# A change to a kernel

A Trainium2 kernel in Tile. Each change is traced through the code before it is run; then its result is given, and at the end why.

## The inputs

From the reference program:

~~~python
D_MODEL = 2048
BATCH = 1
SEQ = 512
DEPTH = 2
D_FOURIER = D_MODEL // 2
FOURIER_GROUPS = 8
FOURIER_GROUP_DIM = D_FOURIER // FOURIER_GROUPS
V_HEAD_DIM = 128
D_ATTN = D_MODEL // 2
N_HEADS = D_ATTN // V_HEAD_DIM
QK_NOPE_DIM = 128
QK_ROPE_DIM = 64
QK_HEAD_DIM = QK_NOPE_DIM + QK_ROPE_DIM
Q_LORA_RANK = D_MODEL // 4
KV_LORA_RANK = D_MODEL // 8
D_MIX = D_FOURIER + D_ATTN
IN_SPLITS = (D_FOURIER, D_FOURIER, Q_LORA_RANK, KV_LORA_RANK, QK_ROPE_DIM, D_ATTN)
D_IN = sum(IN_SPLITS)
ROPE_THETA = 10000.0
Q_BLOCK = 128
NORM_EPS = 1e-6
DEEPNORM_ALPHA = (2 * DEPTH) ** 0.25
DEEPNORM_BETA = (8 * DEPTH) ** -0.25
kernel_name = "hybrid_fnet_mla_deepnorm_adaln"
_drawn_inputs = setup_inputs
def setup_inputs(seed: int = 0) -> dict:
    key = jax.random.key(seed)
    ks = jax.random.split(key, 16)
    f32 = jnp.float32
    x = jax.random.normal(ks[0], (BATCH, SEQ, D_MODEL), f32)
    c = jax.random.normal(ks[1], (BATCH, D_MODEL), f32)
    offs = jax.random.randint(ks[2], (BATCH, 1), 0, SEQ, dtype=jnp.int32)
    positions = (jnp.arange(SEQ, dtype=jnp.int32)[None, :] + offs).astype(jnp.int32)
    w_ada = jax.random.normal(ks[3], (DEPTH, D_MODEL, 3 * D_MODEL), f32) * D_MODEL ** -0.5
    b_ada = 0.02 * jax.random.normal(ks[4], (DEPTH, 3 * D_MODEL), f32)
    w_in = jax.random.normal(ks[5], (DEPTH, D_MODEL, D_IN), f32) * D_MODEL ** -0.5
    q_norm = 1.0 + 0.02 * jax.random.normal(ks[6], (DEPTH, Q_LORA_RANK), f32)
    w_q_b = jax.random.normal(ks[7], (DEPTH, Q_LORA_RANK, N_HEADS * QK_HEAD_DIM), f32) * Q_LORA_RANK ** -0.5
    kv_norm = 1.0 + 0.02 * jax.random.normal(ks[8], (DEPTH, KV_LORA_RANK), f32)
    w_kv_b = jax.random.normal(ks[9], (DEPTH, KV_LORA_RANK, N_HEADS * (QK_NOPE_DIM + V_HEAD_DIM)), f32) * KV_LORA_RANK ** -0.5
    w_fmix = jax.random.normal(ks[10], (DEPTH, FOURIER_GROUPS, FOURIER_GROUP_DIM, FOURIER_GROUP_DIM), f32) * FOURIER_GROUP_DIM ** -0.5
    w_out = jax.random.normal(ks[11], (DEPTH, D_MIX, D_MODEL), f32) * (D_MIX ** -0.5 * DEEPNORM_BETA)
    ln_g = 1.0 + 0.02 * jax.random.normal(ks[12], (DEPTH, D_MODEL), f32)
    ln_b = 0.02 * jax.random.normal(ks[13], (DEPTH, D_MODEL), f32)
    return {"x": x, "c": c, "positions": positions, "w_ada": w_ada, "b_ada": b_ada,
            "w_in": w_in, "q_norm": q_norm, "w_q_b": w_q_b, "kv_norm": kv_norm,
            "w_kv_b": w_kv_b, "w_fmix": w_fmix, "w_out": w_out, "ln_g": ln_g, "ln_b": ln_b}
def setup_inputs(seed=0):
    import zlib
    import numpy as np
    out = dict(_drawn_inputs(seed))
    spreads = {}
    factors = {'b_ada': 7.037, 'q_norm': 8.0, 'w_q_b': 4.681, 'kv_norm': 8.0}
    for name, (base, spread) in spreads.items():
        noise = np.random.default_rng([zlib.crc32(name.encode()), seed]).standard_normal(out[name].shape)
        drawn = base * np.exp(spread * noise) if base else spread * noise
        out[name] = __import__('jax').numpy.asarray(drawn.astype(out[name].dtype))
    for name, factor in factors.items():
        out[name] = (out[name] * factor).astype(out[name].dtype)
    return out
~~~

## The kernel

This version passes the check below. Parts that the changes do not touch are left out, as marked.

~~~python
import math
from contextlib import ExitStack
import concourse.bass as bass
import concourse.tile as tile
from concourse import mybir
from concourse.masks import make_identity
from concourse._compat import with_exitstack
F32 = mybir.dt.float32
F32R = mybir.dt.float32r
I32 = mybir.dt.int32
AF = mybir.ActivationFunctionType
ALU = mybir.AluOpType
AX = mybir.AxisListType
PSUM = bass.MemoryType.PSUM
DRAM = bass.MemoryType.DRAM
P = 128
S = 512
D = 2048
NT = S // P
NK = D // P
H = 8
G = 8
DEPTH = 2
DIN = 3904
U0, Z0, CQ0, CKV0, ZA0 = 0, 1024, 2048, 2560, 2880
# ... lines 26 to 33 left out
class Unit:
    def __init__(self, load, conv):
        self.load_fn, self.conv_fn = load, conv
        self.raw = self.out = None
    def load(self):
        if self.raw is None:
            self.raw = self.load_fn()
    def conv(self):
        if self.out is None:
            self.load()
            self.out = self.conv_fn(self.raw)
class Stream:
# ... lines 46 to 51 stand in the diff
        self.start(1)
        self.pos += 1
        return self.units[self.pos - 1].out
    def start(self, extra=0):
        i, n = self.pos, len(self.units) if self.limit is None else self.limit
        for j in range(i, min(n, i + extra + self.ac)):
            self.units[j].conv()
        for j in range(i, min(n, i + extra + self.ar)):
            self.units[j].load()
@with_exitstack
def trunk_kernel(ctx: ExitStack, tc: tile.TileContext, x, c, positions, w_ada, b_ada, w_in, q_norm,
                 w_q_b, kv_norm, w_kv_b, w_fmix, w_out, ln_g, ln_b, dft, chan, invf, odds, out):
# ... lines 64 to 73 stand in the diff
    wrp = ctx.enter_context(tc.tile_pool(name="wrp", bufs=3))
    acp = ctx.enter_context(tc.tile_pool(name="acp", bufs=2))
    bp = ctx.enter_context(tc.tile_pool(name="bp", bufs=35))
    adp = ctx.enter_context(tc.tile_pool(name="adp", bufs=6))
    t2p = ctx.enter_context(tc.tile_pool(name="t2p", bufs=9))
    smp = ctx.enter_context(tc.tile_pool(name="smp", bufs=4))
    psa = ctx.enter_context(tc.tile_pool(name="psa", bufs=4, space=PSUM))
    psm = ctx.enter_context(tc.tile_pool(name="psm", bufs=4, space=PSUM))
    drp = ctx.enter_context(tc.tile_pool(name="drp", bufs=1, space=DRAM))
    uid = [0]
    def nm(s):
        uid[0] += 1
        return f"{s}{uid[0]}"
    def big(shape, dt=F32R):
        return bp.tile(shape, dt, tag="b", name=nm("b"))
    def wraw(shape):
        return wrp.tile(shape, F32, tag="wr", name=nm("wr"))
    def t2(shape, dt=F32):
        return t2p.tile(shape, dt, tag="t2", name=nm("t2"))
    def sm(n, tag):
        return smp.tile([P, n], F32, tag=tag, name=nm(tag), bufs=4 if tag in ('mx', 'ssum') else 2)
    def pa():
        return psa.tile([P, 512], F32, tag="pa", name=nm("pa"))
    def pm():
        return psm.tile([P, 512], F32, tag="pm", name=nm("pm"))
    def f(ap):
        return ap.bitcast(F32)
    def split(hi, lo, src):
        A.copy(hi, src)
        V.tensor_tensor(lo, src, f(hi), op=ALU.subtract)
    def mm3(o, lh, ll, rh, rl, first, last):
        PE.matmul(o, lh, rh, start=first, stop=False)
        PE.matmul(o, lh, rl, start=False, stop=False)
        PE.matmul(o, ll, rh, start=False, stop=last)
# ... lines 108 to 118 left out
    for tb in range(NT):
# ... lines 120 to 125 left out
    ident = const.tile([P, P], F32, name="ident")
    make_identity(nc, ident)
    odd = const.tile([1, 258], F32R, name="odd")
    GP.dma_start(odd, odds)
    identr = const.tile([P, P], F32R, name="identr")
    V.tensor_copy(identr, ident)
    mhalf = const.tile([P, 4], F32, name="mhalf")
    V.memset(mhalf, -0.5)
    cact = const.tile([P, NK], F32, name="cact")
    A.activation(cact, ct, AF.Silu)
    def rsqrt_eps(dst, src, n, tag, mul=1.0):
        t = sm(n, tag + "_v")
        V.tensor_scalar(t, src, mul, EPS, op0=ALU.mult, op1=ALU.add)
        GP.tensor_tensor(dst, t, mhalf[:, :n], op=ALU.pow)
    pv = pm()
    PE.transpose(out=pv[:, :108], in_=vec, identity=ident[:108, :108])
    vecT = const.tile([P, 108], F32, name="vecT")
    V.tensor_copy(vecT, pv[:, :108])
# ... lines 144 to 150 stand in the diff
        w, o = sum(n for _, n in pieces), 0
        if l == 0 and pieces[0][0] < SZ[0] * P:
            t = big([P, nr, w], F32)
        else:
            t = adp.tile([P, nr, w], F32, tag="ada", name=nm("ada"))
        for c0, n in pieces:
            (GP if l == 1 and c0 >= 32 * P else SP).dma_start(t[:, :, o:o + n],
                         w_ada[l].rearrange("(p r) c -> p r c", p=P)[:, r:r + nr, c0:c0 + n])
            o += n
        return t
    def ada_finish(l, red, c0, n, parts):
        m, b = (t.rearrange("p (a k) -> p a k", k=16)[:, c0 // 16:c0 // 16 + parts, c0 % 16:c0 % 16 + n]
                for t in (modT[l], vecT[:, 48 * l:48 * l + 48]))
# ... lines 164 to 173 left out
    def ada(l, pieces, cols, tiles=None):
# ... lines 175 to 177 left out
        acc = acp.tile([P, 1024], F32, tag="acc", name=nm("acc"))[:, :two * w].rearrange("p (a n) -> p a n", a=two)
# ... lines 179 to 209 left out
    def finish_late(steps=None):
        for e in list(late):
            if steps is not None:
                e[0] -= steps
            if steps is None or e[0] <= 0:
                late.remove(e)
                e[1]()
# ... lines 217 to 225 left out
        for k0, nk in STEPS[1:]:
# ... lines 227 to 229 left out
        for l, lo, hi in ((0, 32, 48), (1, 0, 32), (1, 32, 48)):
# ... lines 231 to 234 left out
    bg = background()
    stop = [False]
    credit = [0.0]
    def bg_step(n):
        finish_late(1)
        credit[0] += n
        while credit[0] >= 0.999:
            credit[0] -= 1.0
            if not stop[0]:
                stop[0] = next(bg, False)
# ... lines 245 to 247 left out
        rstd = sm(1, tag + "_rstd")
# ... lines 249 to 252 left out
    def normalise(t, sums=None):
        nmr, nmean = sm(1, 'nmr'), sm(1, 'nmean')
        if sums is not None:
            acc, rstd = sm(2, 'lnacc'), sm(1, 'ln_rstd')
            def junk():
                return adp.tile([P, 1024], F32, tag="ada", name=nm("junk"))
            V.tensor_scalar(nmean, sums[:, 0:1], sums[:, 1:2], -1.0 / D, op0=ALU.add, op1=ALU.mult)
            for j in range(2):
                A.activation(junk(), t[j], AF.Square, bias=nmean, accum_out=acc[:, j:j + 1])
            var = sm(1, 'var')
            V.tensor_scalar(var, acc[:, 0:1], acc[:, 1:2], None, op0=ALU.add)
            rsqrt_eps(rstd, var, 1, 'ln', 1.0 / D)
        else:
            stats = bns()
            for j in range(4):
                V.bn_stats(stats[:, j], t[j // 2][:, (j % 2) * 512:(j % 2) * 512 + 512])
            mv, rstd = ln_stats(stats, 'ln')
            V.tensor_scalar(nmean, mv[:, 0:1], -1.0, None, op0=ALU.mult)
        V.tensor_tensor(nmr, nmean, rstd, op=ALU.mult)
        for j in range(2):
            A.activation(t[j], t[j], AF.Identity, scale=rstd, bias=nmr)
    def transposed(xh, k):
        ps = pm()
        for tb in range(NT):
# ... lines 277 to 279 left out
    def make_h(l, src, k):
        t = t2([P, S])
        A.activation(t, src, AF.Identity, scale=modT[l][:, 16 + k:17 + k], bias=modT[l][:, k:k + 1])
        hk = big([P, 2, S])
        split(hk[:, 0], hk[:, 1], t)
        return hk
    for tb in range(NT):
        normalise(xt[tb])
    def dense(src, row0, col0, n, nr=2):
        def load():
            t = wraw([P, nr, n])
            SP.dma_start(t, src[row0:row0 + nr * P, col0:col0 + n].rearrange("(r p) c -> p r c", p=P))
            return t
        def conv(t):
            h, l = big([P, nr, n]), big([P, nr, n])
# ... lines 295 to 300 stand in the diff
        return vecT[:, 104 + 2 * l + i:105 + 2 * l + i]
    def scaled(hi, lo, src, g):
        A.activation(hi, src, AF.Copy, scale=g)
        V.scalar_tensor_tensor(out=lo, in0=src, scalar=g, in1=f(hi), op0=ALU.mult, op1=ALU.subtract)
    def wq_unit(l, h0, nh, off, n):
        def load():
            t = wraw([P, 4, nh, n])
            for k in range(4):
                SP.dma_start(t[:, k], w_q_b[l, k * P:(k + 1) * P, :].rearrange(
                    "p (h c) -> p h c", c=192)[:, h0:h0 + nh, off:off + n])
            return t.rearrange("p k h c -> p k (h c)")
        def conv(t):
            s = [big([P, 2, 2, nh * n]) for _ in range(2)]
            for k in range(4):
                scaled(s[k // 2][:, 0, k % 2], s[k // 2][:, 1, k % 2], t[:, k], gcol(l, k))
            return lambda a, k: s[k // 2][:, a, k % 2]
        return Unit(load, conv)
    def wkv_unit(l, h0):
        def load():
            t = wraw([P, 2, 512])
            SP.dma_start(t, w_kv_b[l, :, h0 * 256:h0 * 256 + 512].rearrange("(k p) c -> p k c", p=P))
            return t
        def conv(t):
            s = [big([P, 2, 512]) for _ in range(2)]
            for k in range(2):
                scaled(s[k][:, 0], s[k][:, 1], t[:, k], kcol(l, k))
            return lambda a, k: s[k][:, a].rearrange("p (h s c) -> p h s c", h=2, s=2)
        return Unit(load, conv)
    st = Stream(4, 2)
    ends = []
    CQ, CKV, UA, UB = (CQ0, 512), (CKV0, 320), (U0, 512), (U0 + 512, 512)
    ZF = [(Z0, 512), (Z0 + 512, 512)]
    ZA = [(ZA0, 512), (ZA0 + 512, 512)]
    FIRST = [UA, UB, CQ, CKV] + ZF + ZA
    LAST = [UA, CQ, CKV, UB] + ZF + ZA
    def add_groups(src, groups):
        for c0, n in groups:
            for k2 in range(8):
                st.add(dense(src, k2 * 256, c0, n))
    for l in range(DEPTH):
        if l == 0:
            for k0, nk in STEPS:
                for g in FIRST if k0 + nk < NK else LAST:
                    for i, (k, n) in enumerate(pairs(k0, nk)):
                        if k0 + nk == NK and g == ZA[1] and i in (0, 4 // RN0):
# ... lines 346 to 352 stand in the diff
                st.add(dense(w_in[l], k2 * 256, *ZA[1]))
        for h0 in range(0, H, 2):
            st.add(wkv_unit(l, h0))
            st.add(wq_unit(l, h0, 2, 0, 128))
        add_groups(w_out[l], [(c0, 512) for c0 in range(0, D, 512)])
        ends.append(len(st.units))
    def tm_half(banks, w, act, k0, n, first, last, tbs=range(NT)):
        wh, wl = w
        nr = wh.shape[1]
        for tb in tbs:
            ts = slice(tb * P, (tb + 1) * P)
            for i in range(nr):
                a = act[k0 + i]
                mm3(banks[tb][:, :n], a[:, 0, ts], a[:, 1, ts], wh[:, i], wl[:, i],
                    first and i == 0, last and i == nr - 1)
    def fm_half(banks, w, act, k0, first, last):
        wh, wl = w
        nr = wh.shape[1]
        for j in range(4):
            js = slice(j * P, (j + 1) * P)
            for i in range(nr):
                a = act[k0 + i]
                mm3(banks[j], wh[:, i, js], wl[:, i, js], a[:, 0], a[:, 1],
                    first and i == 0, last and i == nr - 1)
    def fourier_weights(l):
        cw, dt = [[None, None], [None, None]], []
        cc = big([P, 2, P], F32)
        GP.dma_start(cc, chan.rearrange("a p c -> p a c"))
        wf = big([P, G, P], F32)
        SP.dma_start(wf, w_fmix[l].rearrange("g m d -> m g d"))
        for hf in range(2):
            for a in range(2):
                ps = pm()
                PE.matmul(ps, cc[:, a], wf[:, hf * 4:hf * 4 + 4].rearrange("p g d -> p (g d)"),
                          start=True, stop=True)
                t = big([P, 2, 512])
                split(t[:, 0], t[:, 1], ps)
                cw[a][hf] = t
        for k in range(2):
            t = big([P, 2, S])
            for a in range(2):
# ... lines 394 to 399 stand in the diff
        sin_t = const.tile([P, NT, 32], F32, name="sin_t")
        cos_t = const.tile([P, NT, 32], F32, name="cos_t")
        ang = t2([P, NT, 32])
        V.tensor_tensor(ang, posf.unsqueeze(2).broadcast_to([P, NT, 32]),
                        invt.unsqueeze(1).broadcast_to([P, NT, 32]), op=ALU.mult)
        turns = t2([P, NT, 32])
        V.tensor_scalar(turns, ang, 1.0 / TWO_PI, MAGIC, op0=ALU.mult, op1=ALU.add)
        V.tensor_scalar(turns, turns, MAGIC, None, op0=ALU.subtract)
        for part_ in (C1, C2, C3):
            V.scalar_tensor_tensor(out=ang, in0=turns, scalar=-part_, in1=ang, op0=ALU.mult, op1=ALU.add)
        V.tensor_scalar(ang, ang, 3.1415925, -3.1415925, op0=ALU.min, op1=ALU.max)
        A.activation(sin_t, ang, AF.Sin)
        A.activation(cos_t, ang, AF.Sin, scale=0.5)
        V.tensor_tensor(cos_t, cos_t, cos_t, op=ALU.mult)
# ... lines 414 to 419 left out
                t = adp.tile([P, 2, S], F32, tag="ada", name=nm("xT"))
# ... lines 421 to 427 left out
    tiles0 = ada_tiles(0, pieces0)
    st.units[0].conv()
    st.units[1].load()
    make_xT(2, XE)
    for _ in ada(0, pieces0, cols0, tiles0):
        pass
    st.units[1].conv()
    finish_late()
    h = [None] * NK
    for k in range(SZ[0]):
# ... lines 438 to 489 stand in the diff
        yf = []
        def fourier(ug, u):
            for j in range(4):
                js = slice(j * P, (j + 1) * P)
                ps, pt = pm(), pm()
                for k in range(2):
                    mm3(ps[:, 0:258], u[k][:, 0, js], u[k][:, 1, js], dt[k][:, 0, 0:258], dt[k][:, 1, 0:258],
                        k == 0, False)
                for a in range(2):
                    PE.matmul(ps[:, 0:258], u[2][0:1, a, js], odd, start=False, stop=a == 1)
                for k in range(2):
                    mm3(pt[:, 0:256], u[2 + k][:, 0, js], u[2 + k][:, 1, js], dt[k][:, 0, 256:512],
                        dt[k][:, 1, 256:512], k == 0, k == 1)
                at = big([P, 2, S])
# ... lines 504 to 510 left out
                pp, pq = pm(), pm()
                mm3(pp[:, 0:258], cwt[:, 0, js], cwt[:, 1, js], at[:, 0, 0:258], at[:, 1, 0:258], True, True)
                mm3(pq[:, 0:256], swt[:, 0, js], swt[:, 1, js], at[:, 0, 256:512], at[:, 1, 256:512], True, True)
                ev = t2([P, 258])
                A.copy(ev, pp[:, 0:258])
                V.tensor_tensor(y[:, 1:256], ev[:, 1:256], pq[:, 1:256], op=ALU.subtract)
                V.tensor_tensor(y[:, 257:512], ev[:, 1:256], pq[:, 1:256], op=ALU.add)
                V.tensor_copy(y[:, 0:257:256], ev[:, 0:257:256])
                yield
        def folded(src):
            u = [None] * 4
            for k in range(2):
                b, e, o = t2([P, S]), t2([P, S]), t2([P, S])
                A.copy(b, src[k + 2])
                V.tensor_tensor(e, src[k], b, op=ALU.add)
                V.tensor_tensor(o, src[k], b, op=ALU.subtract)
                for i, v in ((k, e), (k + 2, o)):
# ... lines 528 to 535 stand in the diff
        def gate_f(zg, zs):
            for j in range(4):
                y = yf[zg * 2 + j // 2][:, j % 2]
                V.tensor_tensor(y, y, zs[j], op=ALU.mult)
        def silu(banks, dst=None):
            zs = [t2([P, S]) if dst is None else dst[j] for j in range(4)]
            for j in range(4):
                A.activation(zs[j], banks[j], AF.Silu)
            return zs
        def latent(src, n, nt):
            if l == 0:
# ... lines 547 to 563 stand in the diff
            for tb in range(NT):
                PE.transpose(out=ps[:, tb * P:(tb + 1) * P], in_=p[tb][:, k * P:(k + 1) * P], identity=ident)
            t = big([P, 2, S])
            split(t[:, 0], t[:, 1], ps)
            return t
        def rotary_key(p):
            kr = t2([P, NT, 64])
            krt = t2([P, NT, 32])
            for tb in range(NT):
                x1, x2 = p[tb][:, 256:288], p[tb][:, 288:320]
                V.tensor_tensor(kr[:, tb, 0:32], x1, cos_t[:, tb], op=ALU.mult)
                V.tensor_tensor(krt[:, tb], x2, sin_t[:, tb], op=ALU.mult)
                V.tensor_tensor(kr[:, tb, 0:32], kr[:, tb, 0:32], krt[:, tb], op=ALU.subtract)
                V.tensor_tensor(kr[:, tb, 32:64], x2, cos_t[:, tb], op=ALU.mult)
# ... lines 578 to 584 stand in the diff
        def transposed_key(kb):
            t = big([P, 2, S])
            for a in range(2):
                ps = pm()
                for tb in range(NT):
                    PE.transpose(out=ps[:, tb * P:(tb + 1) * P].bitcast(F32R),
                                 in_=kb[:, a, tb].rearrange("p d c -> p (d c)"), identity=identr)
                A.copy(t[:, a], ps)
            return t
        cq, ckv, krs = [], [], []
        def latent_q(src):
            p = latent(src, 512, 512)
            yield
            cq.extend(to_feat(p, k) for k in range(4))
        def latent_kv(src):
            p = latent(src, 256, 320)
            kb = rotary_key(p)
            yield
            ckv.extend(to_feat(p, k) for k in range(2))
            yield
            krs.append(transposed_key(kb))
        y = []
        qrs, vs, qs, ks = {}, {}, {}, {}
        def rotary_queries(n):
            pending = []
            for i, (hh, tb) in enumerate((hh, tb) for hh in range(0, H, 4) for tb in range(NT)):
# ... lines 611 to 619 left out
                ts = slice(tb * P, (tb + 1) * P)
# ... lines 621 to 726 left out
        def spill(zg, zs):
            for j in range(4):
                SP.dma_start(szd[zg * 4 + j], zs[j])
        if l == 0:
            for step, (k0, nk) in enumerate(STEPS):
# ... lines 732 to 764 left out
                if step == 0:
                    keep = [pa() for _ in range(NT)]
# ... lines 767 to 774 left out
                def pieces(gen, then=iter(())):
                    def run():
                        next(then, None)
                        for _ in range(2):
                            next(gen, None)
                    return run
                fa = fourier(0, folded(k_group(UA, keep)))
                pq = k_group(CQ, [pm() for _ in range(NT)])
                pkv = k_group(CKV, pas(), pieces(fa))
                lq = latent_q(pq)
                next(lq)
                ub = k_group(UB, pas(), pieces(fa, lq))
                drain(fa)
                lkv = latent_kv(pkv)
                next(lkv)
                fb = fourier(1, folded(ub))
                for i, g in enumerate(ZF):
                    zs = k_group(g, pas(), pieces(fb, lkv))
                    silu(zs, zs)
                    if i == 0:
                        gate_f(0, zs)
                drain(fb)
                gate_f(1, zs)
                rq = rotary_queries(RN0)
                for i, g in enumerate(ZA):
                    zs = k_group(g, pas(), runner(rq) if i else lambda: None)
                    silu(zs, zs)
                    spill(i, zs)
# ... lines 803 to 829 stand in the diff
            if i < len(todo):
                hd, qh = todo[i]
                if l == 0:
                    bg_step(AP)
                es[i] = scores(hd, qh)
                if qh == 1 and hd % 2 == 0 and hd + 2 < H:
                    project(hd + 2)
            if 0 <= i - PL < len(todo):
                pts[i - PL] = probs_T(es.pop(i - PL))
            if i < 4:
                for k in range(2 * i, 2 * i + 2):
                    t = big([P, 2, S])
# ... lines 842 to 845 left out
        st.limit = ends[l]
        rt = [[None, None] for _ in range(NT)]
# ... lines 848 to 854 left out
        def finish_rows(tb):
            mv, rstd = ln_stats(stats[tb], 'out')
            sums = sm(2, 'sums')
            ts = slice(tb * P, (tb + 1) * P)
            n = 512 if l == 1 and tb == NT - 1 else 1024
            for c0 in range(0, D, n):
                j, cs = c0 // 1024, slice(c0 % 1024, c0 % 1024 + n)
                t = rt[tb][j][:, cs]
                V.scalar_tensor_tensor(out=t, in0=t, scalar=mv[:, 0:1], in1=lgb[0][j][:, cs],
                                       op0=ALU.subtract, op1=ALU.mult)
                V.scalar_tensor_tensor(out=t, in0=t, scalar=rstd, in1=lgb[1][j][:, cs], op0=ALU.mult, op1=ALU.add,
                                       accum_out=sums[:, j:j + 1] if l == 0 else None)
                if l == 0:
                    GP.dma_start(xs[ts, c0:c0 + n], t)
# ... lines 869 to 879 stand in the diff
                    tm_half(banks, st.next(), y, k2 * 2, 512, k2 == 0, k2 == 7)
                    if g == 0:
                        tb, j = k2 // 2, k2 % 2
# ... lines 883 to 890 stand in the diff
                if l == 0:
                    while not stop[0]:
                        bg_step(1)
                    finish_late()
                banks = [pa() for _ in range(NT)]
                for k2 in range(KO):
                    tm_half(banks, st.next(), y, k2 * 2, 512, k2 == 0, False)
                ws = [st.next() for _ in range(KO, 8)]
                for i, src in enumerate((ln_g, ln_b)):
# ... lines 900 to 906 stand in the diff
                        mm3(banks[tb], y[k][:, 0, ts], y[k][:, 1, ts], wh[:, k % 2], wl[:, k % 2],
# ... lines 908 to 921 stand in the diff
def _shape_constants():
    import numpy as np
    n = np.arange(256)[:, None]
    a = 2.0 * np.pi * (n * np.arange(257)[None] % S) / S
    d = np.concatenate([np.cos(a), np.sin(a[:, 1:256])], axis=1)
    d[0, :257] = 1 - np.arange(257) % 2
    d = d.astype(np.float32)
    u = d.view(np.uint32)
    hi = ((u + 0x7FF + ((u >> 12) & 1)) & np.uint32(0xFFFFF000)).view(np.float32)
    m = np.arange(P)
    b = 2.0 * np.pi * (np.outer(m, m) % P) / P
    chan = (np.stack([np.cos(b), np.sin(b)]) / 256.0).astype(np.float32)
# ... lines 934 to 936 left out
def kernel(**inputs):
# ... lines 938 to 950 left out
    for name, a in given.items():
        arrays[f"in_{name}_dram"] = a
        args.append(nc.dram_tensor(f"in_{name}_dram", a.shape, _mybir.dt.from_np(a.dtype), kind="ExternalInput").ap())
    for i, (shape, dtype) in enumerate(_OUTS):
        dt = _mybir.dt.from_np(_np.dtype(dtype))
        args.append(nc.dram_tensor(f"out_{i}_dram", shape, dt, kind="ExternalOutput").ap())
# ... lines 957 to 963 left out
~~~

## The check

Each version is built for the chip and then run in the instruction-level simulator with its race detector on. The run must end, and the outputs must be finite and agree with the reference within bounds. A version can fail by a data race, a semaphore race, a deadlock, NaN or inf, wrong values, a read of memory that it has not written, or a refusal by the build. The simulator fills memory that was never written with NaN and refuses most reads of bytes that still belong to an earlier tile. Tile gives a tile its slot at its first write; tiles of one tag take their slots in the order in which the code first writes them, while other ready work may be reordered; a deadlock over slots is found when the kernel is built. The race detector takes semaphore waits and drains, with what follows from them, as order. Queue order serves between TensorE's matmuls and transposes, except in the row-tile case below; on another engine it does not order a compute instruction's write after an earlier compute instruction's read, whatever the distance. It also counts as data races, when nothing orders them, two engines on one PSUM bank and 32-partition quadrant, reads included; two matmuls from different row tiles of one tiling mode into one bank and quadrant; and two Pool instructions in which different Q7 cores both read or both write the same 16 partitions, the cores being counted from each operand's start partition. A wait on an engine's compute instruction covers its earlier compute instructions. Most reads of SBUF or PSUM bytes last written under another tensor's name are refused, padding included.

## Change 1, to the kernel above

~~~diff
--- before.py
+++ after.py
@@ -46,6 +46,8 @@
     def __init__(self, ahead_raw, ahead):
         self.units, self.ar, self.ac, self.pos = [], ahead_raw, ahead, 0
         self.limit = None
+    def ahead(self, raw, conv):
+        self.ar, self.ac = raw, conv
     def add(self, u):
         self.units.append(u)
     def next(self):
@@ -64,10 +66,12 @@
     nc = tc.nc
     SZ = [1, 2, 3, 4, 6]
     LEADS = [0.5, 0.6, 0.7, 0.5, 0.5]
-    ZP, ZL, AP, CP, G1 = 0.5, 1.0, 1.0, 1.4, 0.7
-    DL0, DLY, LATE1 = 2, 3, 4
+    ZP, ZL, AP, CP, G0, G1 = 0.5, 1.0, 1.0, 1.4, 0.7, 1.2
+    DL0, DLY = 2, 3
     KO = 2
     NE, HA = 5, 2
+    ROWS = [0, 2, 1, 3]
+    FW, UAH = 2, 6
     XE, RN0, PL, WL = 8, 2, 1, 2
     V, A, GP, PE, SP = nc.vector, nc.scalar, nc.gpsimd, nc.tensor, nc.sync
     const = ctx.enter_context(tc.tile_pool(name="const", bufs=1))
@@ -144,7 +148,7 @@
     for l in range(DEPTH):
         V.tensor_scalar(vecT[:, 48 * l + 16:48 * l + 32], vecT[:, 48 * l + 16:48 * l + 32], 1.0, None, op0=ALU.add)
     xs = drp.tile([S, D], F32, name="xs")
-    szd = drp.tile([H, P, S], F32, name="szd")
+    szd = drp.tile([2 * H, P, S], F32, name="szd")
     gated = drp.tile([DEPTH, D], F32, name="gated")
     modT = [const.tile([P, 48], F32, name=f"modT{l}") for l in range(DEPTH)]
     def ada_load(l, r, nr, pieces):
@@ -295,6 +299,32 @@
             split(h, l, t)
             return h, l
         return Unit(load, conv)
+    orow = const.tile([P, NK], F32, name="orow")
+    xacc = [None]
+    def fold_unit(src, k):
+        def load():
+            t = wraw([P, 1024])
+            SP.dma_start(t, src[k * P:(k + 1) * P, U0:U0 + 1024])
+            return t
+        def conv(t):
+            w, hi, lo = big([P, 1024], F32), big([P, 1024]), big([P, 1024])
+            c = t.rearrange("p (g c) -> p g c", c=P)
+            e = w[:, 0:512].rearrange("p (g c) -> p g c", c=64)
+            V.tensor_tensor(e[:, :, 1:64], c[:, :, 1:64], c[:, :, 127:64:-1], op=ALU.add)
+            V.tensor_tensor(w[:, 520:1024].rearrange("p (g c) -> p g c", c=63), c[:, :, 1:64], c[:, :, 127:64:-1],
+                            op=ALU.subtract)
+            A.copy(e[:, :, 0], c[:, :, 0])
+            A.copy(w[:, 512:520], c[:, :, 64])
+            split(hi, lo, w)
+            r = orow[:, k:k + 1]
+            if k == 0:
+                xacc[0] = acp.tile([P, 1024], F32, tag="acc", name=nm("xacc"))
+                V.tensor_scalar(xacc[0][:, :520], w[:, :520], r, None, op0=ALU.mult)
+            else:
+                V.scalar_tensor_tensor(out=xacc[0][:, :520], in0=w[:, :520], scalar=r, in1=xacc[0][:, :520],
+                                       op0=ALU.mult, op1=ALU.add)
+            return hi, lo
+        return Unit(load, conv)
     def gcol(l, i):
         return vecT[:, 96 + 4 * l + i:97 + 4 * l + i]
     def kcol(l, i):
@@ -346,7 +376,10 @@
                             st.add(wq_unit(l, 4 * (i > 0), 4, 128, 64))
                         st.add(dense(w_in[l], k * P, *g, n))
         else:
-            add_groups(w_in[l], [UA, UB] + ZF + [CQ, CKV] + ZA[:1])
+            add_groups(w_in[l], [ZA[0], ZF[0]])
+            for k in range(NK):
+                st.add(fold_unit(w_in[l], k))
+            add_groups(w_in[l], [ZF[1], CQ, CKV])
             for k2 in range(8):
                 if k2 in (0, 4):
                     st.add(wq_unit(l, k2, 4, 128, 64))
@@ -394,6 +427,49 @@
                 GP.dma_start(t[:, a], dft[a, k * P:(k + 1) * P, :])
             dt.append(t)
         return cw, dt
+    def folded_constants(l):
+        def keep(shape, dt=F32R):
+            n[0] += 1
+            if n[0] <= 6:
+                return adp.tile(shape, dt, tag="ada", name=nm("fc"))
+            return big(shape, dt)
+        n = [0]
+        cw, nq, dt = [[None, None], [None, None]], [], []
+        cc = big([P, 2, P], F32)
+        GP.dma_start(cc, chan.rearrange("a p c -> p a c"))
+        wf = big([P, G, P], F32)
+        SP.dma_start(wf, w_fmix[l].rearrange("g m d -> m g d"))
+        for hf in range(2):
+            for a in range(3):
+                lhs = big([P, P], F32)
+                if a < 2:
+                    for d in range(2):
+                        V.tensor_copy(lhs[:, d * 64:d * 64 + 64], cc[:, a, 0:64])
+                else:
+                    V.tensor_copy(lhs, cc[:, 0, 64:65].broadcast_to([P, P]))
+                ps = pm()
+                PE.matmul(ps, lhs, wf[:, hf * 4:hf * 4 + 4].rearrange("p g d -> p (g d)"), start=True, stop=True)
+                t = keep([P, 2, 512])
+                if a < 2:
+                    V.memset(f(t), 0.0)
+                    for d in range(2):
+                        rs = slice(d * 64, d * 64 + 64)
+                        o, i = (x.rearrange("p (g e c) -> p g e c", e=2, c=P)[:, :, d] for x in (t[rs, 0], ps[rs]))
+                        A.copy(o, i)
+                        V.tensor_tensor(t[rs, 1].rearrange("p (g e c) -> p g e c", e=2, c=P)[:, :, d], i, f(o),
+                                        op=ALU.subtract)
+                    cw[a][hf] = t
+                else:
+                    for g in range(4):
+                        cs, m = slice(g * P, g * P + P), ident[:, 120 + hf * 4 + g:121 + hf * 4 + g]
+                        scaled(t[:, 0, cs], t[:, 1, cs], ps[:, cs], m)
+                    nq.append(t)
+        for k in range(2):
+            t = keep([P, 2, S])
+            for a in range(2):
+                GP.dma_start(t[:, a], dft[a, k * P:(k + 1) * P, :])
+            dt.append(t)
+        return cw, nq, dt
     def rotary_tables():
         posf = const.tile([P, NT], F32, name="posf")
         V.tensor_copy(posf, posi)
@@ -438,52 +514,67 @@
         h[k] = make_h(0, xT[k // 2][:, k % 2], k)
     st.start()
     make_xT(XE, NK)
-    def half_h(half, k):
+    def pair_h(p, k):
         ps = pm()
-        t = t2([P, S])
-        ts = slice(half * 256, half * 256 + 256)
+        t, v = t2([P, 2, 2, P]), t2([P, 2, 2, P])
         for i in range(2):
-            for tb in (2 * half, 2 * half + 1):
-                o = i * 256 + (tb % 2) * P
-                PE.transpose(out=ps[:, o:o + P], in_=xh[tb][k // 8][:, ((k + i) % 8) * P:][:, :P], identity=ident)
+            for x in range(2):
+                o = (i * 2 + x) * P
+                PE.transpose(out=ps[:, o:o + P], in_=xh[p + 2 * x][k // 8][:, ((k + i) % 8) * P:][:, :P],
+                             identity=ident)
         for i in range(2):
-            m, o = k + i, slice(i * 256, i * 256 + 256)
-            if half == 0:
+            m = k + i
+            A.activation(t[:, i].rearrange("p x t -> p (x t)"), ps[:, i * 256:i * 256 + 256], AF.Identity,
+                         scale=modT[1][:, 16 + m:17 + m], bias=modT[1][:, m:m + 1])
+        V.tensor_tensor(v[:, :, 0], t[:, :, 0], t[:, :, 1], op=ALU.add)
+        V.tensor_tensor(v[:, :, 1], t[:, :, 0], t[:, :, 1], op=ALU.subtract)
+        if p == 0:
+            A.copy(orow[:, k:k + 2], v[:, :, 1, 0])
+        for i in range(2):
+            m = k + i
+            if p == 0:
                 h[m] = big([P, 2, S])
-            A.activation(t[:, o], ps[:, o], AF.Identity, scale=modT[1][:, 16 + m:17 + m], bias=modT[1][:, m:m + 1])
-            split(h[m][:, 0, ts], h[m][:, 1, ts], t[:, o])
+            hi, lo = (h[m][:, a].rearrange("p (x b t) -> p x b t", x=2, b=2)[:, :, p] for a in range(2))
+            split(hi, lo, v[:, i])
     cw = dt = xh = None
     early = []
     for l in range(DEPTH):
         sums = {}
-        def tm_group(g, work=lambda: None):
+        def tm_group(g, work=lambda: None, ada=0):
             banks = [pa() for _ in range(NT)]
             for k2 in range(8):
                 tm_half(banks, st.next(), h, k2 * 2, g[1], k2 == 0, k2 == 7)
-                bg_step(G1)
+                bg_step(ada)
                 if k2 < 7:
                     work()
             return banks
         def first_group():
-            nonlocal cw, dt
-            banks = [pa() for _ in range(NT)]
+            banks = [pa() for _ in range(4)]
+            def part(w, k0, p, last):
+                wh, wl = w
+                for j in range(4):
+                    js = slice(j * P, (j + 1) * P)
+                    o = banks[j].rearrange("p (x b t) -> p x b t", x=2, b=2)[:, :, p]
+                    for i in range(2):
+                        ah, al = (h[k0 + i][:, a].rearrange("p (x b t) -> p x b t", x=2, b=2)[:, :, p]
+                                  for a in range(2))
+                        mm3(o, wh[:, i, js], wl[:, i, js], ah, al, p == 0 and k0 + i == 0, last and i == 1)
             for k2 in range(NE):
-                tm_half(banks, early[k2], h, k2 * 2, 512, k2 == 0, False, (0, 1))
+                part(early[k2], k2 * 2, 0, False)
             for k2 in range(NE, 8):
-                half_h(0, k2 * 2)
+                pair_h(0, k2 * 2)
             for k2 in range(8):
-                half_h(1, k2 * 2)
+                pair_h(1, k2 * 2)
                 if k2 < NE:
-                    tm_half(banks, early[k2], h, k2 * 2, 512, k2 == 0, False, (2, 3))
-            cw, dt = fourier_weights(1)
+                    part(early[k2], k2 * 2, 1, False)
             for k2 in range(NE, 8):
-                tm_half(banks, st.next(), h, k2 * 2, 512, False, k2 == 7)
+                fm_half(banks, st.next(), h, k2 * 2, False, k2 == 7)
             return banks
-        def fm_group(work=lambda: None):
+        def fm_group(work=lambda: None, ada=0):
             banks = [pa() for _ in range(4)]
             for k2 in range(8):
                 fm_half(banks, st.next(), h, k2 * 2, k2 == 0, k2 == 7)
-                bg_step(G1)
+                bg_step(ada)
                 if k2 < 7:
                     work()
             return banks
@@ -528,8 +619,104 @@
                     u[i] = big([P, 2, 512])
                     split(u[i][:, 0], u[i][:, 1], v)
             return u
-        def runner(gen):
-            return lambda: next(gen, None)
+        def u_pass():
+            e, o, b = [pa(), pa()], [pa(), pa()], [pm(), pm()]
+            for k in range(NK):
+                wh, wl = st.next()
+                for p in range(2):
+                    es, os_ = slice(p * P, p * P + P), slice(256 + p * P, 256 + p * P + P)
+                    for bank, ts, cs in ((e[p], es, slice(256, 520)), (b[p], es, slice(0, 256)),
+                                         (o[p], os_, slice(520, 1024))):
+                        mm3(bank[:, :cs.stop - cs.start], h[k][:, 0, ts], h[k][:, 1, ts], wh[:, cs], wl[:, cs],
+                            k == 0, k == NK - 1)
+            un = big([P, 2, 2, 2, P])
+            V.memset(f(un), 0.0)
+            ue, uo = [], []
+            for p in range(2):
+                t = big([P, 2, 512])
+                split(t[:, 0, 256:512], t[:, 1, 256:512], e[p][:, 0:256])
+                split(un[:, 0, p, 0, 120:128], un[:, 0, p, 1, 120:128], e[p][:, 256:264])
+                ue.append(t)
+            for p in range(2):
+                t = big([P, 2, 8, 64])
+                split(t[:, 0, :, 1:64], t[:, 1, :, 1:64], o[p][:, :504].rearrange("p (g c) -> p g c", c=63))
+                for a in range(2):
+                    V.memset(f(t[:, a, :, 0]), 0.0)
+                uo.append(t.rearrange("p a g c -> p a (g c)"))
+            for p in range(2):
+                split(ue[p][:, 0, 0:256], ue[p][:, 1, 0:256], b[p][:, 0:256])
+            onesr = t2([P, P], F32R)
+            V.memset(f(onesr), 1.0)
+            xa = big([P, 1024])
+            xl = big([P, 1024])
+            split(xa[:, :520], xl[:, :520], xacc[0][:, :520])
+            xr = big([1, 2, 512])
+            for c0, c1 in ((0, 256), (256, 520)):
+                ps = pm()
+                PE.matmul(ps[:, :c1 - c0], onesr, xa[:, c0:c1], start=True, stop=False)
+                PE.matmul(ps[:, :c1 - c0], onesr, xl[:, c0:c1], start=False, stop=True)
+                split(xr[0:1, 0, c0:c0 + 256], xr[0:1, 1, c0:c0 + 256], ps[0:1, 0:256])
+                if c1 == 520:
+                    split(un[0:1, 1, 0, 0, 120:128], un[0:1, 1, 0, 1, 120:128], ps[0:1, 256:264])
+            return ue, uo, un, xr
+        def fourier_folded(u):
+            ue, uo, un, xr = u
+            def cosines(dst, kk, rr, n):
+                ps = pm()
+                for k in range(2):
+                    mm3(ps[:, 0:258], kk[k][0], kk[k][1], dt[k][:, 0, 0:258], dt[k][:, 1, 0:258], k == 0, False)
+                for a in range(2):
+                    PE.matmul(ps[:, 0:258], rr[a], odd, start=False, stop=a == 1)
+                split(dst[:, 0, 0:n], dst[:, 1, 0:n], ps[:, 0:n])
+            an = big([P, 2, S])
+            cosines(an, [(un[:, 0, k, 0], un[:, 0, k, 1]) for k in range(2)], [un[0:1, 1, 0, a] for a in range(2)], 258)
+            yield
+            for b in range(4):
+                bs = slice(b * P, b * P + P)
+                at = big([P, 2, S])
+                cosines(at, [(ue[k][:, 0, bs], ue[k][:, 1, bs]) for k in range(2)], [xr[0:1, a, bs] for a in range(2)], 257)
+                ps = pm()
+                for k in range(2):
+                    mm3(ps[:, 0:256], uo[k][:, 0, bs], uo[k][:, 1, bs], dt[k][:, 0, 256:512], dt[k][:, 1, 256:512],
+                        k == 0, k == 1)
+                split(at[:, 0, 257:512], at[:, 1, 257:512], ps[:, 1:256])
+                yield
+                yf.append(big([P, 2, S], F32))
+                for i in range(2):
+                    g = 2 * b + i
+                    y = yf[-1][:, i]
+                    gs = slice((g % 4) * P, (g % 4) * P + P)
+                    c, s_, n = cw[0][g // 4], cw[1][g // 4], nq[g // 4]
+                    pp, pq = pm(), pm()
+                    mm3(pp[:, 0:258], c[:, 0, gs], c[:, 1, gs], at[:, 0, 0:258], at[:, 1, 0:258], True, False)
+                    mm3(pp[:, 0:258], n[:, 0, gs], n[:, 1, gs], an[:, 0, 0:258], an[:, 1, 0:258], False, True)
+                    mm3(pq[:, 0:256], s_[:, 0, gs], s_[:, 1, gs], at[:, 0, 256:512], at[:, 1, 256:512], True, True)
+                    ev = t2([P, 258])
+                    A.copy(ev, pp[:, 0:258])
+                    V.tensor_tensor(y[:, 1:256], ev[:, 1:256], pq[:, 1:256], op=ALU.subtract)
+                    V.tensor_tensor(y[:, 257:512], ev[:, 1:256], pq[:, 1:256], op=ALU.add)
+                    V.tensor_copy(y[:, 0:257:256], ev[:, 0:257:256])
+                    yield
+        def gates():
+            for j in range(8):
+                sz = t2([P, S])
+                SP.dma_start(sz, szd[H + j])
+                yj = yf[j // 2][:, j % 2]
+                V.tensor_tensor(yj, yj, sz, op=ALU.mult)
+                yield
+        def unfolded(banks, dst):
+            for j in range(4):
+                t, z = t2([P, S]), t2([P, S])
+                A.copy(t, banks[j])
+                V.tensor_tensor(z[:, 0:256], t[:, 0:256], t[:, 256:512], op=ALU.add)
+                V.tensor_tensor(z[:, 256:512], t[:, 0:256], t[:, 256:512], op=ALU.subtract)
+                A.activation(z, z, AF.Silu, scale=0.5)
+                SP.dma_start(szd[dst + j], z)
+        def runner(gen, n=1):
+            def run():
+                for _ in range(n):
+                    next(gen, None)
+            return run
         def drain(gen):
             for _ in gen:
                 pass
@@ -547,17 +734,21 @@
                 p = src
             else:
                 t = [big([P, 2, nt], F32) for _ in range(2)]
-                p = [t[tb // 2][:, tb % 2] for tb in range(NT)]
-                for tb in range(NT):
-                    A.copy(p[tb], src[tb][:, :nt])
+                p = [t[tb % 2][:, tb // 2] for tb in range(NT)]
+                for tb in range(2):
+                    b = t2([P, S])
+                    A.copy(b[:, :nt], src[tb + 2][:, :nt])
+                    V.tensor_tensor(p[tb], src[tb][:, :nt], b[:, :nt], op=ALU.add)
+                    V.tensor_tensor(p[tb + 2], src[tb][:, :nt], b[:, :nt], op=ALU.subtract)
+            half = 0.5 if l else 1.0
             ssq = sm(4, 'ssq')
             for tb in range(NT):
                 junk = t2([P, 512])
                 A.activation(junk[:, :n], p[tb][:, :n], AF.Square, accum_out=ssq[:, tb:tb + 1])
             rstd = sm(4, 'rrstd')
-            rsqrt_eps(rstd, ssq, 4, 'rms', 1.0 / n)
+            rsqrt_eps(rstd, ssq, 4, 'rms', half * half / n)
             for tb in range(NT):
-                V.tensor_scalar(p[tb][:, :n], p[tb][:, :n], rstd[:, tb:tb + 1], None, op0=ALU.mult)
+                V.tensor_scalar(p[tb][:, :n], p[tb][:, :n], rstd[:, tb:tb + 1], half, op0=ALU.mult, op1=ALU.mult)
             return p
         def to_feat(p, k):
             ps = pm()
@@ -578,7 +769,10 @@
                 V.tensor_tensor(krt[:, tb], x1, sin_t[:, tb], op=ALU.mult)
                 V.tensor_tensor(kr[:, tb, 32:64], kr[:, tb, 32:64], krt[:, tb], op=ALU.add)
             kb = big([P, 2, NT, 2, 64])
-            split(kb[:, 0, :, 0], kb[:, 1, :, 0], kr)
+            if l == 0:
+                split(kb[:, 0, :, 0], kb[:, 1, :, 0], kr)
+            else:
+                scaled(kb[:, 0, :, 0], kb[:, 1, :, 0], kr, 0.5)
             for a in range(2):
                 V.tensor_copy(kb[:, a, :, 1], f(kb[:, a, :, 0]))
             return kb
@@ -803,27 +997,29 @@
                     if i == 0:
                         next(rq)
         else:
-            fa = fourier(0, folded(first_group()))
-            ub = tm_group(UB, runner(fa))
-            drain(fa)
-            fb = fourier(1, folded(ub))
-            gate_f(0, silu(fm_group(runner(fb))))
-            zs = silu(fm_group(runner(fb)))
+            unfolded(first_group(), 0)
+            st.ahead(4, UAH)
+            unfolded(fm_group(ada=G0), H)
+            cw, nq, dt = folded_constants(1)
+            st.ahead(4, 2)
+            fb = fourier_folded(u_pass())
+            unfolded(fm_group(runner(fb, FW)), H + 4)
             drain(fb)
-            gate_f(1, zs)
-            lq = latent_q(tm_group(CQ))
+            gt = gates()
+            lq = latent_q(tm_group(CQ, runner(gt)))
+            drain(gt)
             next(lq)
-            lkv = latent_kv(tm_group(CKV, runner(lq)))
+            lkv = latent_kv(tm_group(CKV, runner(lq), G1))
             next(lkv)
-            spill(0, silu(fm_group(runner(lkv))))
             rq = rotary_queries(1)
+            def last():
+                next(lkv, None)
+                next(rq, None)
             next(rq)
-            spill(1, silu(fm_group(runner(rq))))
+            unfolded(fm_group(last, G1), 4)
+            drain(lkv)
         project(0)
         drain(rq)
-        if l == 1:
-            drain(bg)
-            finish_late()
         todo = [(hd, qh) for hd in range(H) for qh in range(2)]
         es, pts = {}, {}
         for i in range(len(todo) + WL):
@@ -869,11 +1065,12 @@
                 else:
                     SP.dma_start(out[0, ts, c0:c0 + n], t)
             if l == 0:
-                normalise(rt[tb], sums if tb < NT - 1 else None)
+                normalise(rt[tb], sums if tb != ROWS[-1] else None)
         for g in range(4):
             gs = slice(g * 512, (g + 1) * 512)
             gb = t2([P, 512])
-            SP.dma_start(gb, gated[l:l + 1, gs].broadcast_to([P, 512]))
+            if l == 0 or g > 0:
+                SP.dma_start(gb, gated[l:l + 1, gs].broadcast_to([P, 512]))
             if g < 3:
                 banks = [pa() for _ in range(NT)]
                 for k2 in range(8):
@@ -883,8 +1080,12 @@
                         rt[tb][j] = big([P, 1024], F32)
                         SP.dma_start(rt[tb][j], (x[0] if l == 0 else xs)[tb * P:(tb + 1) * P,
                                                                          j * 1024:(j + 1) * 1024])
-                    if l == 0:
+                    if l == 0 or g == 0:
                         bg_step(CP)
+                if l == 1 and g == 0:
+                    drain(bg)
+                    finish_late()
+                    SP.dma_start(gb, gated[l:l + 1, gs].broadcast_to([P, 512]))
                 for tb in range(NT):
                     residual(g, tb, banks[tb], gb)
             else:
@@ -900,7 +1101,7 @@
                     lgb[i] = [adp.tile([P, 1024], F32, tag='ada', name=nm('lgb')) for _ in range(2)]
                     for j in range(2):
                         SP.dma_start(lgb[i][j], src[l:l + 1, j * 1024:(j + 1) * 1024].broadcast_to([P, 1024]))
-                for tb in range(NT):
+                for tb in ROWS if l == 0 else range(NT):
                     ts = slice(tb * P, (tb + 1) * P)
                     for k in range(KO * 2, NK):
                         wh, wl = ws[k // 2 - KO]
@@ -908,14 +1109,14 @@
                             k == 0, k == NK - 1)
                     residual(g, tb, banks[tb], gb)
                     finish_rows(tb)
-                    if l == 0 and tb == HA:
+                    if l == 0 and tb == ROWS[HA]:
                         xh = rt
                         st.limit = None
                         for k2 in range(NE):
-                            half_h(0, k2 * 2)
+                            pair_h(0, k2 * 2)
                             early.append(st.next())
         if l == 0:
-            stop[0], credit[0] = False, -LATE1
+            stop[0], credit[0] = False, 0.0
 _INS = ['x', 'c', 'positions', 'w_ada', 'b_ada', 'w_in', 'q_norm', 'w_q_b', 'kv_norm', 'w_kv_b',
         'w_fmix', 'w_out', 'ln_g', 'ln_b']
 _OUTS = [((1, 512, 2048), 'float32')]
~~~

### Trace

1. Hunks in order.
 - `Stream.ahead` resets `ar`/`ac`; constants G0, ROWS, FW, UAH arrive and LATE1 goes.
 - `szd` (DRAM) doubles to 2H rows.
 - `orow` (const, [P,16], 64 B) and `fold_unit` (tags wr, b, acc).
 - The layer-1 unit list becomes ZA0, ZF0, 16 folds, ZF1, CQ, CKV, then wq/ZA1 as before.
 - `folded_constants` (six `ada` tiles, b, pm).
 - `pair_h` replaces `half_h` (pm, two t2, h). `first_group` becomes feature-major with strided bank columns.
 - `u_pass`, `fourier_folded`, `gates`, `unfolded` (pa, pm, b, t2, szd).
 - `latent` and `rotary_key` get a half factor. The layer-1 schedule changes, `drain(bg)` moves into the output projection, and the row order becomes ROWS.

2. `pair_h`. For p=0 it transposes `xh[0]` and `xh[2]`; offsets `(i*2+x)*P` are 0, 128, 256, 384, so all 512 columns are written. `t` is [P,2,2,128], 2 KiB, within a t2 slot. Sums go to `v[:, :, 0]`, differences to `v[:, :, 1]`. `h[m]` viewed as (x b t) receives block b=p, so columns 0:256 are sums and 256:512 differences. p=1 fills the other blocks, so every column of h is written before `fm_half` reads it. Rows 0 and 2 are needed first: ROWS[HA] is ROWS[2]=1, reached after rows 0, 2, 1. That need is met. The shift/scale part of modT[1] is finished under `while not stop[0]` ahead of group 3's rows.

3. Do b slots run out at the layer boundary? After five early units, h holds 10, units 0..6 hold 14 (current plus two ahead), and rt holds 8: 32 of 35. `rt[0][0]` and `rt[2][0]` die after k=7, leaving 30. `pair_h(0,10)` makes 32 and `(0,12)` makes 34. At k=14 the transposes come first and free `rt[0][1]` and `rt[2][1]`, so 32, then 34. While row 3 is outstanding, h and unit tiles wait on y and ws; row 3's matmuls need only y, ws and `banks`, already held, so blocked t2 or pm tiles do not close a cycle.

4. `first_group` accumulation. In bank j, `start` is true only at p=0, k=0, first `mm3` term. That clears the bank's bits; the p=0 columns are set. The p=1 columns' first matmul has start false on clear bits and so overwrites, as the Trainium skill's PSUM page states for bits cleared by an earlier first matmul. The last three units run over all 512 columns with first false. Each column gets k 0..9 from `part` and 10..15 from `fm_half`. The sums are complete.

5. `fold_unit` coverage: w columns 0:512 are `e[:, :, 1:64]` plus `e[:, :, 0]`; 512:520 come from c=64; 520:1024 are 8*63=504 columns. All 1024 are written before `split`. Slice `127:64:-1` is 127..65, 63 elements, pairing 1 with 127. Whether the slicing accepts a negative step is not shown; VectorE itself has step -1 patterns by the skill's VectorE page. A residual build risk remains here.

6. Is `orow` written before fold convs? At ZF0's third `next`, position 10, conversion reaches unit 16, the first fold, after both `pair_h` passes. `orow[:, k:k+2]` is filled for k=0,2,...,14. Yes.

7. acc has two slots. `xacc` lives until `split(xa...)`. The remaining ada work can hold the other slot; its chain does not read `xacc`. The ada bodies are left out; an ada accumulator first written after `xacc` may wait for its slot, but no printed line makes the fold wait on that accumulator.

8. Six `ada` tiles in `folded_constants`: hf 2 times a 3 is exactly 6; dt goes to b. While they live, `fm_group(runner(fb, FW))` and CQ pass ada=0, so `credit` stays below 0.999 and no new ada step starts; `drain(fb)` precedes the CKV steps. An ada tile loaded earlier but consumed later in code would delay a constant, yet its consumer needs only its tile, `cact` and acc, so it is ready work that can run first.

9. `u_pass` shapes. Moving widths are 264, 256 and 504, each under 512; banks are four pa and two pm, each within four. e holds w 256:520, so `e[p][:, 0:256]` fills ue's upper half and 256:264 the Nyquist columns. uo's c=0 column is memset; the other 63 are split. `un` is memset whole, then columns 120:128 are written. `xr` takes both halves. `xa`/`xl` are read only in 0:520, as written. A float32 memset through `f()` of tiles later read as float32r puts down 0 and 1, exact in either form.

10. The algebra. Row 0 of the DFT is 1 on even frequencies, and `odd` multiplies the difference at token 0; `xr` is sum over features of w times orow, that row. The ones-matmul replicates it and row 0 is taken. Block-diagonal cw: group g=2b+i uses rows i*64 and e=i, matching `rs`. nq keeps row 120+g through `ident`, where `an` holds bin 64. `at` writes 0:257 and 257:512; pp column 257 is never copied to y. The signs agree with the old `ev` ± `pq`.

11. b slots in the Fourier phase: h 16, dt 2, ue 2, uo 2, xr 1, an 1 make 24; weights 6; one `at`, three yf: 34. ue, uo and xr die before yf[3]. In ZF0 with six ahead: 16+14+1=31. At `folded_constants`, six folds (12), h 16, cc, wf and dt 2 make 32, plus lhs tiles that release after their matmul. All fit.

12. Halving: `unfolded` uses scale 0.5 inside Silu. `latent` squares twice the value, so `half*half/n` and a final `half` are right; the rotary columns are not rescaled there, and `scaled(..., kr, 0.5)` supplies it. Tile tb pairs with tb+2, consistent with h's columns.

13. Stream order at ZA1: `next(rq)` still takes the first wq unit, and `last` advances rq once per trip as before, so the second falls in its old place. lkv's two remaining steps come in `last`, and `drain(lkv)` precedes `project(0)`.

14. `gated`: at layer 1, g=0, the old early DMA is guarded off; `drain(bg)`, `finish_late()` and the load into gb precede `residual`. Groups 1..3 load afterwards. `szd[H+j]` is written by `unfolded` with H and H+4 before `gates`. DRAM tiles are tracked.

15. Weighing: nothing printed produces unwritten reads, an unordered pair or a slot cycle. The riskiest new access is the strided p=1 accumulation in `first_group`, closed by `p == 0 and k0 + i == 0`. Next are the six `ada` tiles, closed by the zero ada rate until `drain(fb)`. The reversed slice and left-out ada code carry the remaining doubt. The forecast is a pass.

Verdict before the run: it passes the check (chance of passing: 72 in 100).

### Result

The version passed the check. It also gave the right result on a Trainium2 chip.

## Why change 1 passed

A near version read memory that it had not written, or went out of bounds:

~~~text
RuntimeError: Attempt to read data for sbuf tensor b1589_8395 (id: 1210) accessed memory that's potentially conflicting with
  - b1558_8209 (line 92, id: 1185)
~~~

From that version to this one:

~~~diff
--- before.py
+++ after.py
@@ -662,5 +662,5 @@
         def fourier_folded(u):
             ue, uo, un, xr = u
-            def cosines(dst, kk, rr):
+            def cosines(dst, kk, rr, n):
                 ps = pm()
                 for k in range(2):
@@ -668,12 +668,12 @@
                 for a in range(2):
                     PE.matmul(ps[:, 0:258], rr[a], odd, start=False, stop=a == 1)
-                split(dst[:, 0, 0:257], dst[:, 1, 0:257], ps[:, 0:257])
+                split(dst[:, 0, 0:n], dst[:, 1, 0:n], ps[:, 0:n])
             an = big([P, 2, S])
-            cosines(an, [(un[:, 0, k, 0], un[:, 0, k, 1]) for k in range(2)], [un[0:1, 1, 0, a] for a in range(2)])
+            cosines(an, [(un[:, 0, k, 0], un[:, 0, k, 1]) for k in range(2)], [un[0:1, 1, 0, a] for a in range(2)], 258)
             yield
             for b in range(4):
                 bs = slice(b * P, b * P + P)
                 at = big([P, 2, S])
-                cosines(at, [(ue[k][:, 0, bs], ue[k][:, 1, bs]) for k in range(2)], [xr[0:1, a, bs] for a in range(2)])
+                cosines(at, [(ue[k][:, 0, bs], ue[k][:, 1, bs]) for k in range(2)], [xr[0:1, a, bs] for a in range(2)], 257)
                 ps = pm()
                 for k in range(2):
@@ -1006,5 +1006,7 @@
             unfolded(fm_group(runner(fb, FW)), H + 4)
             drain(fb)
-            lq = latent_q(tm_group(CQ, runner(gates())))
+            gt = gates()
+            lq = latent_q(tm_group(CQ, runner(gt)))
+            drain(gt)
             next(lq)
             lkv = latent_kv(tm_group(CKV, runner(lq), G1))
~~~

The place that breaks most easily is the narrow accumulation into `pp` in `fourier_folded`. One `mm3` call reads `an[:, 0, 0:258]` and `an[:, 1, 0:258]`, so column 257 of `an` must be written under that tile's own name.

For `at` this holds. `cosines(..., 257)` writes columns 0 to 256, and `split(at[:, 0, 257:512], at[:, 1, 257:512], ps[:, 1:256])` writes 257 to 511. Nothing else writes `an`, so the line that keeps it right is its call ending in `258`. `ps[:, 0:258]` is fully written by the matmuls, so the extra column has a defined source.

The near version's `cosines` always split `0:257`. Column 257 of `an` then kept bytes of the previous `b` tile. The message reports a read of `b1589_8395` meeting `b1558_8209`. Likely these are `an` and the slot's earlier tenant, as the message does not map names to variables.

The deciding rule is the stated check: most reads of bytes last written under another tensor's name are refused, this matmul's among them, even if the result is unused. Column 257 of `pp` is copied to `ev` but never reaches `y`, so by the code the near version's output would not depend on it. A chip run of the near version: not run.

The trace in hindsight. The forecast was right. Step 10 came nearest: it recounted `at` as "0:257 and 257:512" and saw that "pp column 257 is never copied to y". It never asked who writes column 257 of `an`, which the matmul reads whether or not `y` uses it, so the real risk stayed unclosed. The pass settles step 5's doubt about the reversed slice and step 8's about the six `ada` tiles. Step 3's claim on blocked t2 tiles rested on the left-out `residual`; step 7 and part of step 8 on the left-out `ada` body; step 13 on the left-out part of `rotary_queries`.

To carry over. When one helper fills several tiles that are later read over the same column range, check for each tile separately that its writes reach the last column read, including a padding column whose result is discarded.
